# A change to a kernel

A Trainium2 kernel in raw Bass. Each change is traced through the code before it is run; then its result is given, and at the end why.

## The inputs

From the reference program:

~~~python
D_MODEL = 1024
BATCH = 1
SEQ = 256
DEPTH = 2
MIX_WIDTH = D_MODEL
HEAD_DIM = 64
ATTN_WIDTH = D_MODEL // 2
N_Q_HEADS = ATTN_WIDTH // HEAD_DIM
N_KV_HEADS = N_Q_HEADS // 4
KV_WIDTH = N_KV_HEADS * HEAD_DIM
WINDOW = 128
BLOCK = 128
ROPE_THETA = 500000.0
ROPE_DIM = HEAD_DIM // 4
CONV_WIDTH = D_MODEL // 4
CONV_K = 3
POOL_WIDTH = D_MODEL // 4
POOL_WINDOWS = (2, 4, 8, 16)
POOL_GROUP = POOL_WIDTH // len(POOL_WINDOWS)
IN_WIDTH = ATTN_WIDTH + 2 * KV_WIDTH + 3 * CONV_WIDTH + POOL_WIDTH
IN_SPLITS = (ATTN_WIDTH,
             ATTN_WIDTH + KV_WIDTH,
             ATTN_WIDTH + 2 * KV_WIDTH,
             ATTN_WIDTH + 2 * KV_WIDTH + CONV_WIDTH,
             ATTN_WIDTH + 2 * KV_WIDTH + 2 * CONV_WIDTH,
             ATTN_WIDTH + 2 * KV_WIDTH + 3 * CONV_WIDTH)
PEER_HEADS = 8
PEER_NKEYS = 128
PEER_EXPERTS = PEER_NKEYS * PEER_NKEYS
PEER_QDIM = 256
PEER_TOPK = 16
PEER_CHUNK = 128
EPS = 1e-6
MASK_VALUE = -1e30
RMS_EPS = 1e-6
Q_BLOCK = 128
def setup_inputs(seed=0):
    out = dict(first_inputs(seed))
    for name, value in second_inputs(seed + 1).items():
        if name != "x":
            out[name + "_2"] = value
    return out
def setup_inputs(seed=0):
    import zlib
    import numpy as np
    out = dict(_drawn_inputs(seed))
    spreads = {}
    factors = {'norm1_g': 3.192,
     'norm2_g': 20.043,
     'q_norm_g': 8.0,
     'k_norm_g': 8.0,
     'attn_sink': 8.0,
     'mla_q_norm_2': 5.907,
     'mla_kv_norm_2': 2.963,
     'pool_scale': 2.942,
     'rel_bias_2': 3.349,
     'norm_mix_post_2': 6.021,
     'norm_mlp_pre_2': 5.667,
     'norm_mlp_post_2': 6.268,
     'diff_lambda_2': 6.849,
     'diff_subln_2': 8.0}
    for name, (base, spread) in spreads.items():
        noise = np.random.default_rng([zlib.crc32(name.encode()), seed]).standard_normal(out[name].shape)
        drawn = base * np.exp(spread * noise) if base else spread * noise
        out[name] = __import__('jax').numpy.asarray(drawn.astype(out[name].dtype))
    for name, factor in factors.items():
        out[name] = (out[name] * factor).astype(out[name].dtype)
    return out
~~~

## The kernel

This version passes the check below. Parts that the changes do not touch are left out, as marked.

~~~python
from contextlib import ExitStack
from itertools import groupby
import numpy as np
import concourse.bass as bass
from concourse import mybir
F32 = mybir.dt.float32
F32R = mybir.dt.float32r
I32 = mybir.dt.int32
U32 = mybir.dt.uint32
ALU = mybir.AluOpType
ACT = mybir.ActivationFunctionType
X = mybir.AxisListType.X
# ... lines 13 to 15 left out
T = S // P
# ... lines 17 to 59 left out
        self.full, self.free, self.per_full = full, free, per_full
        self.at, self.per, self.base, self.nth = {}, {}, {}, {}
        n, base = len(full), 0
        for block, names in uses.items():
            layers = names if isinstance(names, tuple) else (names,) * DEPTH
            self.base[block], self.per[block] = base, len(layers[-1]) // n
            for l, uses_l in enumerate(layers):
                assert len(uses_l) % n == 0, (block, len(uses_l), n)
                for i, name in enumerate(uses_l):
                    assert self.at.setdefault((block, name), i % n) == i % n, (block, name)
                    self.nth[block, l, name] = base + i // n + 1
                base += len(uses_l) // n
    def buf(self, block, name):
        return self.at[block, name]
    def count(self, block, l, name):
        if isinstance(l, int):
            return self.nth[block, l, name]
        return l * self.per[block] + self.nth[block, 0, name]
    def free_at(self, block, l, name):
        return self.free[self.buf(block, name)], self.count(block, l, name)
    def full_at(self, block, l, name, more=0):
        return self.full[self.buf(block, name)], (self.count(block, l, name) + more) * self.per_full
    def emptied_at(self, block, l, name):
        return self.free[self.buf(block, name)], self.count(block, l, name) + 1
    def full_sem(self, block, name):
        return self.full[self.buf(block, name)]
    def free_sem(self, block, name):
        return self.free[self.buf(block, name)]
class Signal:
    def __init__(self, sem, a=0, b=0, step=1, primed=0):
        self.sem, self.step, self.primed = sem, step, primed
        self.per = {"a": a, "b": b}
        self.base = {"a": 0, "b": DEPTH * a}
    def at(self, block, l, k):
        return self.sem, (self.base[block] + l * self.per[block] + k) * self.step + self.primed
    def two_before(self, block, l, k):
        return self.sem, self.base[block] + l * self.per[block] + k
class Region:
    def __init__(self, tensor, start=0):
        self.t, self.at = tensor, start
    def take(self, *shape):
        n = int(np.prod(shape))
        v = self.t[:, self.at:self.at + n]
        self.at += n
        if len(shape) == 2:
            v = v.rearrange("p (a b) -> p a b", a=shape[0])
        elif len(shape) == 3:
            v = v.rearrange("p (a b c) -> p a b c", a=shape[0], b=shape[1])
        elif len(shape) == 4:
            v = v.rearrange("p (a b c d) -> p a b c d", a=shape[0], b=shape[1], c=shape[2])
        return v
def spread(ap, axis, n):
    v = ap.unsqueeze(axis)
    shape = list(v.shape)
    shape[axis] = n
    return v.broadcast_to(shape)
SLABS_A = [f"in{i}" for i in range(4)] + ["out0", "out1"] + [f"wq{i}" for i in range(4)]
SLABS = {
    "a": (["ada2", "ada3"] + SLABS_A, SLABS_A),
    "b": ["dq", "dk", "dv", "mq", "mk", "mv", "misc"] + [f"g{i}" for i in range(6)]
         + [f"br{c}" for c in range(NB)] + ["wo0", "wo1"] + [f"up{i}" for i in range(8)]
         + [f"dn{i}" for i in range(8)],
}
ACCS_A = [f"in{i}" for i in range(4)] + [f"sc{i}" for i in range(4)]
ACCS_A += ["out0", "out1", "wq0", "s0", "wq1", "s1", "wq2", "s2", "wq3", "s3"]
ACCS = {
    "a": (["ada2", "ada3", "ada0", "ada1"] + ACCS_A, ACCS_A),
    "b": ["dq", "dk", "sc0", "dv", "sc1", "mq", "sc2", "mk", "sc3", "mv", "sc4", "misc0", "sc5", "misc1",
          "g0", "uq0", "uq1", "g1", "ukv0", "ukv1", "g2", "sc6", "g3", "sc7", "g4", "sc8", "g5", "sc9"]
         + [f"br{c}_{n}" for c in range(NB) for n in range(GC)] + ["wo0", "wo1"]
         + [f"up{i}" for i in range(8)] + ["dn0", "dn1"],
}
TURNS_A = ["h1_0", "h1_1", "keys", "q0", "q1", "k", "pool0", "pool1"] + [f"pv{g}" for g in range(4)]
TURNS_END = ["h2_0", "h2_1", "pairs0", "pairs1"]
TURNS = {
    "a": (TURNS_A + ["mix0", "mix1", "gain2", "shift2"] + TURNS_END,
          ["gain1", "shift1"] + TURNS_A[:8] + ["gain2", "shift2"] + TURNS_A[8:] + ["mix0", "mix1"] + TURNS_END),
    "b": [f"h_{i}" for i in range(2)] + [f"pv{g}" for g in range(4)] + ["cq", "ckv", "pv4", "pv5"]
         + [f"qm{i}" for i in range(4)] + [f"km{i}" for i in range(4)] + ["pv6", "pv7", "pv8", "bt0", "bt1", "pv9"]
         + [f"bt{i}" for i in range(2, 6)] + [f"mx_{i}" for i in range(4)] + [f"hm_{i}" for i in range(2)],
}
MLP = SLABS["b"][-16:]
PROJ = SLABS["b"][:13]
LATE = SLABS["b"][13:18]
TURNED = ("dq", "dk", "mq", "mk")
def slab_widths(block, name):
    if block == "a":
        return KD * 256 if name == "in3" else 4096
    return {"misc": KD * 416}.get(name, 4096)
PACKED = {"a": [f"ada{i}" for i in range(12)] + SLABS_A, "b": SLABS["b"]}
PACK_AT = {}
for _block in PACKED:
    PACK_AT[_block], _at = {}, 0
    for _name in PACKED[_block]:
        PACK_AT[_block][_name] = _at
        _at += slab_widths(_block, _name)
PROBS = {
    "a": ["h1_2", "h1_3"] + [f"pt{g}_{i}" for g in range(4) for i in range(2)] + ["h2_2", "h2_3"],
    "b": ["h_2", "h_3"] + [f"pt{g}_{i}" for g in range(10) for i in range(2)] + ["hm_2", "hm_3"],
}
STEMS = ("wo", "dn")
SQUARES = [(0, "x0"), (0, "x1"), (0, "x2"), (1, "t0"), (1, "t1"), (1, "x0"), (1, "x1"), (1, "x2"), (DEPTH, "t0"), (DEPTH, "t1")]
for _l in range(DEPTH):
    SQUARES += [(DEPTH + _l, n) for n in ("wo0", "m0", "wo1", "m1", "dn0")]
    SQUARES += [(DEPTH + _l + 1, "t0")] if _l + 1 < DEPTH else []
    SQUARES += [(DEPTH + _l, "dn1")]
    SQUARES += [(DEPTH + _l + 1, "t1")] if _l + 1 < DEPTH else []
SQUARES_AT = {k: i + 1 for i, k in enumerate(SQUARES)}
ROOTS_A = [(0, "h1"), (0, "qk"), (0, "x1"), (0, "x2"), (1, "t0"), (1, "t1"), (1, "qk"), (1, "x1"), (1, "x2")]
ROOTS = {k: i + 1 for i, k in enumerate(
    ROOTS_A + SQUARES[8:10] + [k for l in range(DEPTH) for k in [(DEPTH + l, "c"), (DEPTH + l, "dh")]
                               + SQUARES[10 + 8 * l:18 + 8 * l]])}
ROOT_HEADS = {"h1": T, "qk": T * QKH, "c": 2 * T, "dh": T * DH}
DIAGONALS_A = [(0, "x1"), (0, "x2"), (1, "t0"), (1, "t1"), (1, "x1"), (1, "x2")]
GAINS_A = [(0, 2), (1, 1), (1, 2)]
X_PARTS = [k for k in SQUARES if k[1][:2] not in ("wo", "dn")]
X_PARTS_AT = {k: i + 1 for i, k in enumerate(X_PARTS)}
SLAB_ENDS = {
    "a": {},
    "b": {"misc": "misc1", "br0": "br0_1", "br1": "br1_1", "br2": "br2_1", "dn7": "dn1"},
}
def two_blocks(nc, io, out):
    ctx = ExitStack()
    with ctx:
        def sem(name):
            return ctx.enter_context(nc.semaphore(name))
        def sb(name, shape, dt=F32):
# ... lines 187 to 227 left out
        qk_ready = Signal(sem("qk_ready"), a=1, b=4)
# ... lines 229 to 507 left out
        def qpair(t, j):
            return z[:, t, j * P:j * P + P]
# ... lines 510 to 783 left out
        def _(pe):
# ... lines 785 to 845 left out
            def turn(block, l, use, blocks, rows=P):
                ring, bank = turned_bank(block, use)
                pe.wait_ge(*ring.free_at(block, l, use))
                for i, src in enumerate(blocks):
                    ins = pe.transpose(bank[0:rows, i * P:i * P + P], src, ident[:])
                ins.then_inc(ring.full_sem(block, use), 1)
            def turn_rows(block, l, prefix, src, chunks=KD):
                for g in range(chunks // 2):
                    turn(block, l, f"{prefix}{g}",
                         [src[:, t, (2 * g + c) * P:(2 * g + c + 1) * P] for c in range(2) for t in range(T)])
            def turn_halves(block, l, prefix, k):
                for g in range(4):
                    if g % 2 == 0:
                        pe.wait_ge(*h_ready.at(block, l, k + g // 2))
                    turn(block, l, f"{prefix}{g}",
# ... lines 861 to 895 left out
            def wait_turned(block, l, *uses):
                for u in uses:
                    pe.wait_ge(*(probs if u in PROBS[block] else turns).emptied_at(block, l, u))
            def score(block, l, g):
                d = group(block, g)
                use = f"sc{g}"
                pe.wait_ge(*accs.free_at(block, l, use))
                b = accs.buf(block, use)
                for hh in range(2):
                    for t in range(T):
                        ins = pe.matmul(acc[:, b, 2 * hh + t, :], d["q"](hh, t), d["k"](hh), start=True, stop=True)
                ins.then_inc(accs.full_sem(block, use), 1)
# ... lines 908 to 925 left out
                    pe.wait_ge(*probs.emptied_at(block, l, f"pt{g}_{hh}"))
                    for t in range(T):
                        for kt in range(2):
                            u = 2 * hh + t
                            ins = pe.matmul(turn_ps[:, b, u * P:u * P + d["dv"]], pt[:, u, kt, :], d["v"](hh, kt),
                                            start=(kt == 0), stop=(kt == 1))
                ins.then_inc(turns.full_sem(block, use), 1)
            for r in (accs, turns, probs):
                for f in r.free:
                    pe.sem_inc(f, 1)
            pe.sem_inc(gates_full.sem, 2)
            pe.sem_inc(gates_kept.sem, 2)
            for l in range(DEPTH):
                def ada_added(s, dst):
                    pe.wait_ge(ada_sum, s + 1)
                    pe.matmul(dst, ones, ada_acc[:, s % 2], start=True, stop=True).then_inc(ada_out, 1)
                if l == 0:
                    for i in (2, 3, 0):
                        use = f"ada{i}"
                        pe.wait_ge(*accs.free_at("a", l, use))
                        dst = acc_nat(accs.buf("a", use))[:, 0, :]
                        if i == 2:
                            pe.wait_ge(c_ready, 1)
                        if i:
                            pe.wait_ge(*slabs.full_at("a", l, use))
                            w = w8("a", use)
                        else:
                            pe.wait_ge(start_slab, 32)
                            w = lambda k: start_w[:, k, :]
                        for k in range(KD):
                            pe.matmul(dst, cbc[:, k, :], w(k), start=(k == 0), stop=False)
                        if i == 2:
                            pe.wait_ge(tiles_clear, 1)
                            pe.wait_ge(start_bias, 16)
                        pe.matmul(dst, ones, bias0[:, 512 * i:512 * i + 512], start=False, stop=True)\
                            .then_inc(accs.full_sem("a", use), 1)
                    pe.wait_ge(ada_sum, 1)
                    pe.wait_ge(*accs.free_at("a", l, "ada1"))
                    pe.matmul(acc_nat(accs.buf("a", "ada1"))[:, 0, :], ones, ada_acc[:, 0], start=True, stop=True)\
                        .then_inc(accs.full_sem("a", "ada1"), 1)
                    pe.wait_ge(consts_in, 16 * N_CONSTS)
                    turn_halves("a", l, "h1_", 1)
                else:
                    turn_scaled(l, "h1_", ("t0", "t1"))
                wait_turned("a", l, "h1_0", "h1_1", "h1_2", "h1_3")
                gemm_nat("a", l, "in0")
                pe.wait_ge(*params.at("a", l, params.per["a"]))
                turn("a", l, "keys", [keys0[:, f, :] for f in range(2)])
                w = w8("a", "in1")
                pe.wait_ge(*slabs.full_at("a", l, "in1"))
                pe.wait_ge(*accs.free_at("a", l, "in1"))
                b = accs.buf("a", "in1")
                for t in range(T):
                    for k in range(KD):
                        pe.matmul(acc[:, b, t, :], hT[:, k, t * P:t * P + P], w(k, 0, 256),
                                  start=(k == 0), stop=(k == KD - 1))
                for j in range(2):
                    ins = columns_T(acc[:, b, 2 + j, :], w, hT, 256 + j * P)
                ins.then_inc(accs.full_sem("a", "in1"), 1)
                if l == 0:
# ... lines 986 to 991 stand in the diff
                b = accs.buf("a", "in3")
                for t in range(T):
                    for k in range(KD):
# ... lines 995 to 1006 stand in the diff
                for g in range(4):
                    r = 64 * (g % 2)
                    for kt in range(T):
# ... lines 1010 to 1016 stand in the diff
                pe.sem_inc(passed["pe"], 1)
                pooled = turn_ps[:, turns.buf("a", "pool1"), :].rearrange("p (c s) -> p c s", c=2)
                for g in range(4):
                    r = 64 * (g % 2)
                    ins = pe.matmul(pooled[r:r + 64, g // 2, :], pool_wt[r:r + 64, g // 2, :],
                                    plT[r:r + 64, g // 2, :], start=True, stop=True)
                ins.then_inc(turns.full_sem("a", "pool1"), 1)
                if l == 0:
                    pe.wait_ge(ada_kept, 2)
                else:
                    turn_vector(l, "gain2", gain2)
                for g in range(4):
                    turn_probs("a", l, g)
                    if g + 2 < 4:
                        score("a", l, g + 2)
                    if l and g == 1:
                        turn_vector(l, "shift2", mod[:, 3])
                    values("a", l, g)
                if l == 0:
                    ada_added(3, prob_ps[:, 0])
                    ada_added(4, prob_ps[:, 1])
                pe.wait_ge(*mix_ready.at("a", l, 1))
                turn_rows("a", l, "mix", oa, chunks=4)
                wait_turned("a", l, "mix0", "mix1")
                pe.wait_ge(*conv_ready.at("a", l, 1))
                pe.wait_ge(*turns.emptied_at("a", l, "pool1"))
                gemm_nat("a", l, "out0", lhs=mixT)
                if l == 0:
                    pe.wait_ge(ada_kept, 4)
                    ada_added(5, prob_ps[:, 0])
                    ada_added(6, prob_ps[:, 1])
                w = w8("a", "out1")
                pe.wait_ge(*slabs.full_at("a", l, "out1"))
                pe.wait_ge(*accs.free_at("a", l, "out1"))
                for t in range(T):
                    for k in range(KD):
                        ins = pe.matmul(acc_nat(accs.buf("a", "out1"))[:, t, :], mixT[:, k, t * P:t * P + P], w(k),
                                        start=(k == 0), stop=(k == KD - 1))
                    ins.then_inc(accs.full_sem("a", "out1") if t else first_rows.sem, 1)
                if l == 0:
                    pe.wait_ge(ada_kept, 6)
                    turn_vector(l, "gain2", gain2)
                    turn_vector(l, "shift2", mod[:, 3])
                turn_scaled(l, "h2_", ("x1", "x2"))
                wait_turned("a", l, "h2_0", "h2_1", "h2_2", "h2_3", "keys")
                def queries(h, f):
                    c, odd = divmod(h, 2)
                    use, j = f"wq{c}", 2 * odd + f
                    if j == 0:
                        pe.wait_ge(*slabs.full_at("a", l, use))
                    if c and j < 3:
                        pe.wait_ge(*pq_part.at("a", l, 3 * (c - 1) + j + 1))
                    else:
                        pe.wait_ge(*accs.free_at("a", l, use))
                    columns_T(acc[:, accs.buf("a", use), 2 * f + odd, :], w8("a", use), hT, j * P)\
                        .then_inc(wq_part.sem if j < 3 else accs.full_sem("a", use), 1)
                def route(h, f):
                    c, odd = divmod(h, 2)
                    use, j = f"s{c}", 2 * odd + f
# ... lines 1076 to 1117 left out
                def turn_pairs():
                    pe.wait_ge(*pairs_ready.at("a", l, 1))
                    pe.wait_ge(*picked.at("a", l, POOLC))
                    turn("a", l, "pairs0", [pairs[:, i, t, :] for i in range(2) for t in range(T)])
                    pe.wait_ge(*pairs_ready.at("a", l, 2))
                    turn("a", l, "pairs1", [pairs[:, 2, t, :] for t in range(T)])
# ... lines 1124 to 1222 left out
            for l in range(DEPTH):
# ... lines 1224 to 1229 left out
                score("b", l, 0)
# ... lines 1231 to 1233 left out
                score("b", l, 1)
# ... lines 1235 to 1237 left out
                score("b", l, 2)
# ... lines 1239 to 1241 left out
                score("b", l, 3)
# ... lines 1243 to 1246 left out
                score("b", l, 4)
# ... lines 1248 to 1251 left out
                score("b", l, 5)
                proj_nat(l, "misc1", "misc", 384, 32, again=True)
                pe.wait_ge(*qk_ready.at("b", l, 1))
                turn("b", l, "cq", [bt2[:, t, c * P:c * P + P] for c in range(2) for t in range(T)])
                pe.wait_ge(*qk_ready.at("b", l, 2))
                turn("b", l, "ckv", [bt[:, t, 0:P] for t in range(T)])
# ... lines 1258 to 1282 left out
                pe.wait_ge(*qk_ready.at("b", l, 3))
                for i in range(4):
                    turn("b", l, f"qm{i}", [qn[:, t, (2 * i + c) * LQ:(2 * i + c + 1) * LQ] for c in range(2) for t in range(T)],
                         rows=LQ)
                pe.wait_ge(*qk_ready.at("b", l, 4))
                for i in range(4):
                    turn("b", l, f"km{i}", [kf[:, t, (2 * i + c) * LQ:(2 * i + c + 1) * LQ] for c in range(2) for t in range(T)],
                         rows=LQ)
                wait_turned("b", l, "km2", "km3")
                score("b", l, 6)
                proj_nat(l, "g3", "g3")
                turn_probs("b", l, 6)
                score("b", l, 7)
# ... lines 1296 to 1298 left out
                score("b", l, 8)
# ... lines 1300 to 1302 left out
                score("b", l, 9)
                values("b", l, 8)
                def turn_branch(c):
                    pe.wait_ge(*mix_ready.at("b", l, c + 1))
                    for i in range(2):
                        turn("b", l, f"bt{2 * c + i}", [ob[:, t, c * BW + (2 * i + q) * P:c * BW + (2 * i + q + 1) * P]
                                                       for q in range(2) for t in range(T)])
                def mixed_turned(first):
                    pe.wait_ge(*mix_ready.at("b", l, 4 + first // 2))
                    for g in (first, first + 1):
                        turn("b", l, f"mx_{g}", [bn[:, t, (2 * g + c) * P:(2 * g + c + 1) * P] for c in range(2) for t in range(T)])
# ... lines 1314 to 1472 left out
        def _(act):
# ... lines 1474 to 1478 left out
            def keep_acc(block, l, use, *pairs):
                act.wait_ge(*accs.full_at(block, l, use))
                for dst, src in pairs[:-1]:
                    act.copy(dst, src)
                act.copy(*pairs[-1]).then_inc(accs.free_sem(block, use), 1)
            def nat(block, use, n=512):
                return acc_nat(accs.buf(block, use), n)
            def whole(block, use):
                return acc[:, accs.buf(block, use)]
# ... lines 1488 to 1512 left out
            def exps(block, l, g):
                act.wait_ge(*sm_ready.at(block, l, g + 1))
                s = sm_of(block)
                if block == "a":
                    act.activation(esink[:, g % 2], esink[:, g % 2], ACT.Exp)
                for u in range(4):
                    ins = act.activation(s[:, g % 2, u], s[:, g % 2, u], ACT.Exp, bias=nm[:, g % 2, u:u + 1],
                                         accum_out=den[:, g % 2, u:u + 1])
                ins.then_inc(p_ready.sem, 1)
            act.wait_ge(c_in, 16)
            act.activation(csg, cT, ACT.Exp, scale=-1.0).then_inc(c_exp, 1)
            act.wait_ge(tiles_clear, 1)
            load(start_bias, bias0[0:1], io["b_ada"][0:1, 0:2048])
            load(gains_in.sem, gain1, wide(io["norm1_g"][0], D))
            load(consts_in, small[:, 64:168], io["k_small"])
            load(consts_in, ident[:], io["k_ident"])
            load(consts_in, posi.bitcast(I32), io["pos_turned"])
            load(consts_in, iota[:], io["k_iota"])
            def small_params(l):
                pr = params.sem
                load(pr, qg, wide(io["q_norm_g"][l], HD))
                load(pr, kg, wide(io["k_norm_g"][l], HD))
                load(pr, sinks, wide(io["attn_sink"][l], 8))
                with nc.allow_non_contiguous_dma(reason="a vector with one element a partition"):
                    for k in range(3):
                        load(pr, conv_w[:, :, k], io["conv_w"][l][k].rearrange("(c p) -> p c", p=P))
                    load(pr, pool_s, io["pool_scale"][l].rearrange("(c p) -> p c", p=P))
            def wide_params(l):
                pr = params.sem
                pw = io["pool_w"][l].rearrange("(a b) c e -> b c a e", b=2)
                for b in range(2):
                    load(pr, pool_wt[64 * b:64 * b + 64], pw[b])
                load(pr, window, io["k_window"])
                load(pr, pool_m.rearrange("p t g s -> p (t g s)"), io["k_pool"])
            def ada_copied(s, dst, src):
                act.wait_ge(ada_out, s)
                act.copy(dst, src).then_inc(ada_kept, 1)
            for l in range(DEPTH):
                load(params.sem, keys0, io["peer_keys"][l].rearrange("f k d -> k f d"))
                if l == 0:
                    small_params(0)
                for g in (0, 2):
                    if l == 0:
                        keep_turned(act, "a", l, f"h1_{g}", hT[:, 2 * g:2 * g + 2, :])
                    else:
                        act.wait_ge(*turns.emptied_at("a", l, "shift1"))
                        keep_scaled(act, l, "h1_", g)
                if l == 0:
                    act.wait_ge(angle_ready, 1)
                    act.activation(sinA.rearrange("p t e -> p (t e)"), redu[:, 0:16], ACT.Sin)
                    act.activation(sinB.rearrange("p t e -> p (t e)"), redu[:, 16:48], ACT.Sin)
                    act.activation(cosA.rearrange("p t e -> p (t e)"), absr[:, 0:16], ACT.Sin)
                    act.activation(cosB.rearrange("p t e -> p (t e)"), absr[:, 16:48], ACT.Sin).then_inc(trig_done, 1)
                    wide_params(0)
                    load(gains_in.sem, gain2, wide(io["norm2_g"][0], D))
                keep_acc("a", l, "in0", *((z[:, t, 0:QW].rearrange("p (j hh e) -> p hh j e", hh=2, j=4),
                                           nat("a", "in0")[:, t].rearrange("p (hh j e) -> p hh j e", hh=2, j=4))
                                          for t in range(T)))
                keep_turned(act, "a", l, "keys", keysT.rearrange("p f k -> p (f k)"), n=2 * P)
                keep_acc("a", l, "in1", (z[:, :, 512:768], whole("a", "in1")[:, 0:2]),
                         (zT[:, 0:2], whole("a", "in1")[:, 2:4]))
                if l == 0:
# ... lines 1575 to 1587 stand in the diff
                    ins = act.activation(mixT[:, 6 + c, :], pooled[:, c], ACT.Copy, scale=pool_s[:, c:c + 1])
                ins.then_inc(turns.free_sem("a", "pool1"), 1)
                if l:
                    keep_turned(act, "a", l, "gain2", gainT, n=KD)
                exps("a", l, 1)
                for g in range(4):
                    keep_probs(act, "a", l, g, 0)
                    if l and g == 1:
                        keep_turned(act, "a", l, "shift2", shiftT, n=KD)
                    if g + 2 < 4:
                        act.wait_ge(*turns.full_at("a", l, f"pv{g}"))
                        exps("a", l, g + 2)
                if l == 0:
                    for s in (3, 4):
                        ada_copied(s, mod_flat[:, 512 * ADA_ORDER[s]:512 * ADA_ORDER[s] + 512], prob_ps[:, (s - 1) % 2])
                keep_turned(act, "a", l, "mix0", mixT[:, 0:2])
                if l == 0:
                    for s in (5, 6):
                        ada_copied(s, mod_flat[:, 512 * ADA_ORDER[s]:512 * ADA_ORDER[s] + 512], prob_ps[:, (s - 1) % 2])
                x_squares((l, "x0"), [(x[:, t, 0:512], sq[:, 0, t:t + 1]) for t in range(T)],
                          sm.rearrange("p a b s -> p (a b s)"))
                for t in range(T):
                    x_squares((l, f"x{t + 1}"), [(x[:, t, 512:1024], sq[:, 1, t:t + 1])],
                              sm.rearrange("p a b s -> p (a b s)"))
                    root_on_diagonal_a(l, f"x{t + 1}", t)
                if l == 0:
                    act.wait_ge(*turns.emptied_at("a", l, "shift2"))
                for g in (0, 2):
                    keep_scaled(act, l, "h2_", g)
                act.wait_ge(*probs.emptied_at("a", l, "h2_3"))
                act.drain()
                act.copy(hTr[:, 0], hT[:]).then_inc(htr_hi.sem, 1)
                def wq_kept(h, f):
                    c, odd = divmod(h, 2)
                    use, j = f"wq{c}", 2 * odd + f
                    act.wait_ge(*(wq_part.at("a", l, 3 * c + j + 1) if j < 3 else accs.full_at("a", l, use)))
                    act.copy(pqT[:, c % 2, j], whole("a", use)[:, 2 * f + odd])\
                        .then_inc(pq_part.sem if j < 3 else accs.free_sem("a", use), 1)
                def s_kept(h, f):
                    c, odd = divmod(h, 2)
                    use, j = f"s{c}", 2 * odd + f
                    act.wait_ge(*(s_part.at("a", l, 3 * c + j + 1) if j < 3 else accs.full_at("a", l, use)))
                    act.copy(scores[:, :, 2 * h + f], whole("a", use)[:, 2 * f + odd].rearrange("p (t k) -> p t k", t=T))\
                        .then_inc(sk_part.sem if j < 3 else accs.free_sem("a", use), 1)
                def candidates(h):
                    act.wait_ge(*lists_ready.at("a", l, h + 1))
                    act.copy(top_f[:, :, 2 * h:2 * h + 2], top_i.bitcast(U32)[:, :, 2 * h:2 * h + 2])
                    for t in range(T):
                        first, second = top_v[:, t, 2 * h], top_v[:, t, 2 * h + 1]
                        for i, at, n in ROWS:
                            act.activation(cand[:, t, h, at:at + n], second[:, 0:n], ACT.Identity, bias=first[:, i:i + 1])
                        ins = act.activation(cand[:, t, h, 56:64], first[:, 8:16], ACT.Identity, bias=second[:, 0:1])
                    ins.then_inc(cand_ready.sem, 1)
                if l == 0:
                    load(t5_in, onehot[0:BUCKETS, :], io["k_onehot"])
                    load(t5_in, relb[0:BUCKETS, :], io["rel_bias_2"])
                    load(t5_in, flip, io["k_flip"])
                    load(t5_in, causal_a, io["k_causal"].rearrange("p t s -> p (t s)"))
                wq_kept(0, 0)
                for h in range(PH):
# ... lines 1648 to 1794 left out
            for l in range(DEPTH):
# ... lines 1796 to 1843 left out
                keep_acc("b", l, "dq", (dqT, whole("b", "dq")))
                proj_split(4)
                proj_split(5)
                keep_acc("b", l, "dk", (dkT, whole("b", "dk")))
                exps("b", l, 0)
                proj_split(6)
                proj_split(7)
                keep_acc("b", l, "dv", (dv, nat("b", "dv")))
                keep_probs(act, "b", l, 0, 0)
                exps("b", l, 1)
                proj_split(8)
                proj_split(9)
                keep_acc("b", l, "mq", (mqT, whole("b", "mq")))
                keep_probs(act, "b", l, 1, 0)
                act.wait_ge(*turns.full_at("b", l, "pv0"))
                exps("b", l, 2)
                proj_split(10)
                proj_split(11)
                keep_acc("b", l, "mk", (mkT, whole("b", "mk")))
                keep_probs(act, "b", l, 2, 0)
                exps("b", l, 3)
                proj_split(12)
                proj_split(13)
                keep_acc("b", l, "mv", (mv, nat("b", "mv")))
                keep_probs(act, "b", l, 3, 0)
                exps("b", l, 4)
                proj_split(14)
                proj_split(15)
                keep_acc("b", l, "misc0", (cc[:, :, 0:384], nat("b", "misc0", 384)))
                keep_probs(act, "b", l, 4, 0)
                exps("b", l, 5)
                keep_acc("b", l, "misc1", (cc[:, :, 384:416], nat("b", "misc1", 32)))
# ... lines 1876 to 1880 left out
                keep_acc("b", l, "uq0", (qn[:, :, 0:512], nat("b", "uq0")))
                keep_acc("b", l, "uq1", (qn[:, :, 512:768], nat("b", "uq1", 256)))
# ... lines 1883 to 1885 left out
                keep_acc("b", l, "ukv0", (kv[:, :, 0:512], nat("b", "ukv0")))
                keep_acc("b", l, "ukv1", (kv[:, :, 512:1024], nat("b", "ukv1")))
# ... lines 1888 to 1894 left out
                exps("b", l, 6)
# ... lines 1896 to 1899 left out
                exps("b", l, 7)
# ... lines 1901 to 1904 left out
                exps("b", l, 8)
# ... lines 1906 to 1924 left out
                exps("b", l, 9)
# ... lines 1926 to 1962 left out
                for i in range(16):
                    if i < 15:
                        slab_high(i + 1)
                    if i < 8:
# ... lines 1967 to 1970 left out
                        act.activation(relu_b[:, i % 2], whole("b", use), ACT.Relu).then_inc(accs.free_sem("b", use), 1)
# ... lines 1972 to 2008 left out
        def _(dve_):
# ... lines 2010 to 2070 left out
            def ada_first(s):
                for p in range(4):
                    if p == 0:
                        if s >= 3:
                            dve.wait_ge(ada_out, s - 2)
                        dve.wait_ge(bias_row_in, 16 * s)
                    ada_piece(s, p, start_pieces, ada_acc[:, s % 2], bias_row)
                dve.drain().then_inc(ada_sum, 1)
# ... lines 2079 to 2088 left out
            def masked(block, l, g):
                d, s, use = group(block, g), sm_of(block), f"sc{g}"
# ... lines 2091 to 2175 left out
                dve.drain()
                dve.tensor_tensor(absr, absr, redu, ALU.min)
                dve.drain()
                dve.tensor_scalar(absr, absr, float(np.pi / 2), None, ALU.add).then_inc(angle_ready, 1)
            dve.wait_ge(x_in, 16)
            for l in range(DEPTH):
                if l == 0:
                    mean_squares(x, hn, D).then_inc(var_ready.sem, 1)
                    dve.wait_ge(*gains_in.at("a", l, 1))
                    for i in (2, 3):
                        if i == 3:
                            dve.wait_ge(start_bias, 16)
                            for p in range(4):
                                ada_piece(0, p, start_pieces, ada_acc[:, 0], bias0[:, 512:1024])
                            dve.drain().then_inc(ada_sum, 1)
                        use, cols = f"ada{i}", slice(512 * i - 1024, 512 * i - 512)
                        dve.wait_ge(*accs.full_at("a", l, use))
                        dve.scalar_tensor_tensor(gain1[:, cols], acc_nat(accs.buf("a", use))[:, 0, :], 1.0, gain1[:, cols],
                                                 ALU.add, ALU.mult).then_inc(accs.free_sem("a", use), 1)
                    dve.drain()
                    dve.wait_ge(*root_at(rstd_ready, l, "h1"))
                    for t in range(T):
                        dve.scalar_tensor_tensor(hn[:, t], x[:, t], rstd[:, t:t + 1], gain1, ALU.mult, ALU.mult)
                    dve.drain()
                    for h in range(2):
                        use, cols = f"ada{h}", slice(512 * h, 512 * h + 512)
                        dve.wait_ge(*accs.full_at("a", l, use))
                        dve.tensor_tensor(hn[:, :, cols], hn[:, :, cols], spread(acc_nat(accs.buf("a", use))[:, 0, :], 1, T),
                                          ALU.add).then_inc(accs.free_sem("a", use), 1)
                        dve.drain().then_inc(h_ready.sem, 1)
                else:
                    variance((l, "t1"), False, slice(1, T))
                    gains_turned(l, 1)
                for g in (1, 3):
                    if l == 0:
                        keep_turned(dve, "a", l, f"h1_{g}", hT[:, 2 * g:2 * g + 2, :])
                    else:
                        keep_scaled(dve, l, "h1_", g)
                if l == 0:
                    angles()
                    ada_first(1)
                    ada_first(2)
                    dve.wait_ge(trig_done, 1)
                else:
                    dve.scalar_tensor_tensor(gain2, mod[:, 4], 1.0, gain2, ALU.add, ALU.mult).then_inc(gains_made, 1)
                    dve.tensor_copy(gate2, mod[:, 5])
                dve.wait_ge(*params.at("a", l, params.per["a"]))
                dve.memset(conv_u[:, :, 0:1], 0.0)
                dve.memset(conv_u[:, :, S + 1:S + 2], 0.0)
                dve.wait_ge(*accs.emptied_at("a", l, "in0"))
                dve.wait_ge(*accs.emptied_at("a", l, "in1"))
                square_means(sq_a, z[:, :, 0:QKH * HD], T * QKH, HD).then_inc(var_ready.sem, 1)
                dve.wait_ge(*root_at(rstd_ready, l, "qk"))
                heads = z[:, :, 0:QKH * HD].rearrange("p t (h e) -> p t h e", e=HD)
                for t in range(T):
                    dve.tensor_tensor(heads[:, t], heads[:, t], spread(rstd[:, t * QKH:(t + 1) * QKH], 2, HD), ALU.mult)
                dve.drain()
                for t in range(T):
                    dve.tensor_tensor(heads[:, t, 0:8], heads[:, t, 0:8], spread(qg, 1, 8), ALU.mult)
                    dve.tensor_tensor(heads[:, t, 8:10], heads[:, t, 8:10], spread(kg, 1, 2), ALU.mult)
# ... lines 2236 to 2245 stand in the diff
                    dve.tensor_tensor(conv_u[:, :, 1:S + 1], zT[:, 0:2], zT[:, 4:6], ALU.mult)
                    dve.drain()
                    for c in range(2):
                        dve.tensor_scalar(conv_a[:, c], conv_u[:, c, 0:S], conv_w[:, c, 0:1], None, ALU.mult)
                    dve.drain()
                    for k in (1, 2):
                        for c in range(2):
                            dve.scalar_tensor_tensor(conv_a[:, c], conv_u[:, c, k:k + S], conv_w[:, c, k:k + 1],
                                                     conv_a[:, c], ALU.mult, ALU.add)
                        dve.drain()
# ... lines 2256 to 2265 stand in the diff
                dve.drain().then_inc(mix_ready.sem, 1)
                keep_turned(dve, "a", l, "mix1", mixT[:, 2:4])
                if l == 0:
                    ada_first(5)
                    ada_first(6)
                    dve.wait_ge(*gains_in.at("a", l, 2))
                if l == 0:
                    dve.wait_ge(ada_kept, 6)
                    dve.scalar_tensor_tensor(gain2, mod[:, 4], 1.0, gain2, ALU.add, ALU.mult).then_inc(gains_made, 1)
                dve.wait_ge(*accs.full_at("a", l, "out0"))
                dve.tensor_tensor(hn[:, :, 0:512], acc_nat(accs.buf("a", "out0")), spread(mod[:, 2, 0:512], 1, T), ALU.mult)\
                    .then_inc(accs.free_sem("a", "out0"), 1)
                dve.drain()
                dve.tensor_tensor(x[:, :, 0:512], x[:, :, 0:512], hn[:, :, 0:512], ALU.add)
                x_done()
                for t in range(T):
                    dve.wait_ge(*(accs.full_at("a", l, "out1") if t else first_rows.at("a", l, 1)))
                    ins = dve.tensor_tensor(hn[:, t, 512:1024], acc_nat(accs.buf("a", "out1"))[:, t], mod[:, 2, 512:1024], ALU.mult)
                    if t:
                        ins.then_inc(accs.free_sem("a", "out1"), 1)
                    dve.drain()
                    dve.tensor_tensor(x[:, t, 512:1024], x[:, t, 512:1024], hn[:, t, 512:1024], ALU.add)
                    x_done()
                    variance((l, f"x{t + 1}"), True, slice(t, t + 1))
                if l == 0:
                    gains_turned(l, 2)
                else:
                    dve.wait_ge(*turns.emptied_at("a", l, "gain2"))
                    dve.wait_ge(*turns.emptied_at("a", l, "shift2"))
                for g in (1, 3):
                    keep_scaled(dve, l, "h2_", g)
                dve.wait_ge(*htr_hi.at("a", l, 1))
                dve.tensor_tensor(hTr[:, 1], hT[:], hTr[:, 0].bitcast(F32), ALU.subtract).then_inc(htr_lo.sem, 1)
                def best16(rows):
                    for s, v, i in rows:
                        dve.max(v[:, 0:8], s)
                    dve.drain()
                    for s, v, i in rows:
                        dve.max_index(i[:, 0:8], v[:, 0:8], s)
                    dve.drain()
                    for s, v, i in rows:
                        dve.match_replace(s, v[:, 0:8], s, -3.4e38)
                    dve.drain()
                    for s, v, i in rows:
                        dve.max(v[:, 8:16], s)
                    dve.drain()
                    for s, v, i in rows:
                        ins = dve.max_index(i[:, 8:16], v[:, 8:16], s)
                    return ins
                bu, tu = best_p.bitcast(U32), top_i.bitcast(U32)
                def lists(h, *fs):
                    c, odd = divmod(h, 2)
                    j = 2 * odd + fs[-1]
                    dve.wait_ge(*(sk_part.at("a", l, 3 * c + j + 1) if j < 3 else accs.emptied_at("a", l, f"s{c}")))
                    dve.sem_inc(passed["dve"], 1)
                    ins = best16([(scores[:, t, 2 * h + f], top_v[:, t, 2 * h + f], tu[:, t, 2 * h + f])
                                  for t in range(T) for f in fs])
                    if fs[-1]:
                        ins.then_inc(lists_ready.sem, 1)
                def best_of(h):
# ... lines 2326 to 2450 left out
            for l in range(DEPTH):
# ... lines 2452 to 2500 left out
                ins.then_inc(qk_ready.sem, 1)
# ... lines 2502 to 2504 left out
                ins.then_inc(qk_ready.sem, 1)
# ... lines 2506 to 2526 left out
                rotate(q4[:, :, :, NOPE:NOPE + 16], q4[:, :, :, NOPE + 16:LQ], cosB, sinB, rt).then_inc(qk_ready.sem, 1)
# ... lines 2528 to 2542 left out
                ins.then_inc(qk_ready.sem, 1)
# ... lines 2544 to 2739 left out
~~~

## The check

Each version is built for the chip and then run in the instruction-level simulator with its race detector on. The run must end, and the outputs must be finite and agree with the reference within bounds. A version can fail by a data race, a semaphore race, a deadlock, NaN or inf, wrong values, a read of memory that it has not written, or a refusal by the build. The simulator fills memory that was never written with NaN and refuses most reads of bytes that still belong to an earlier tile.

## Change 1, to the kernel above

~~~diff
--- before.py
+++ after.py
@@ -986,6 +986,13 @@
                     ada_added(1, prob_ps[:, 0])
                     ada_added(2, prob_ps[:, 1])
                 gemm_T("a", l, "in2")
+                pe.wait_ge(*qk_ready.at("a", l, 1))
+                for n in range(2):
+                    turn("a", l, f"q{n}", [qpair(t, 2 * n + c) for c in range(2) for t in range(T)])
+                turn("a", l, "k", [z[:, t, 512:640] for t in range(T)])
+                wait_turned("a", l, "q0", "q1", "k")
+                score("a", l, 0)
+                score("a", l, 1)
                 pe.wait_ge(*slabs.full_at("a", l, "in3"))
                 pe.wait_ge(*accs.free_at("a", l, "in3"))
                 w = w8("a", "in3")
@@ -995,12 +1002,6 @@
                         ins = pe.matmul(acc[:, b, t, :], hT[:, k, t * P:t * P + P], w(k, 0, 256),
                                         start=(k == 0), stop=(k == KD - 1))
                 ins.then_inc(accs.full_sem("a", "in3"), 1)
-                pe.wait_ge(*qk_ready.at("a", l, 1))
-                for n in range(2):
-                    turn("a", l, f"q{n}", [qpair(t, 2 * n + c) for c in range(2) for t in range(T)])
-                turn("a", l, "k", [z[:, t, 512:640] for t in range(T)])
-                wait_turned("a", l, "q0", "q1", "k")
-                score("a", l, 0)
                 pe.wait_ge(*accs.emptied_at("a", l, "in3"))
                 pe.wait_ge(*turns.free_at("a", l, "pool0"))
                 pooled = turn_ps[:, turns.buf("a", "pool0"), :].rearrange("p (c s) -> p c s", c=2)
@@ -1010,7 +1011,6 @@
                         ins = pe.matmul(pooled[r:r + 64, g // 2, :], z[:, kt, 768 + 64 * g:832 + 64 * g],
                                         pool_m[:, kt, g, :], start=(kt == 0), stop=(kt == 1))
                 ins.then_inc(turns.full_sem("a", "pool0"), 1)
-                score("a", l, 1)
                 pe.wait_ge(*turns.emptied_at("a", l, "pool0"))
                 pe.sem_inc(passed["pe"], 1)
                 pe.wait_ge(*turns.free_at("a", l, "pool1"))
@@ -1575,13 +1575,13 @@
                     for s in (1, 2):
                         ada_copied(s, mod_flat[:, 512 * ADA_ORDER[s]:512 * ADA_ORDER[s] + 512], prob_ps[:, (s - 1) % 2])
                 keep_acc("a", l, "in2", (zT[:, 2:6], whole("a", "in2")))
-                keep_acc("a", l, "in3", (z[:, :, 768:1024], whole("a", "in3")[:, 0:2]))
                 keep_turned(act, "a", l, "q0", qT[:, 0:2])
                 if l == 0:
                     keep_turned(act, "a", l, "q1", qT[:, 2:4])
                 keep_turned(act, "a", l, "k", kT, n=S)
+                exps("a", l, 0)
+                keep_acc("a", l, "in3", (z[:, :, 768:1024], whole("a", "in3")[:, 0:2]))
                 keep_turned(act, "a", l, "pool0", plT)
-                exps("a", l, 0)
                 act.wait_ge(*turns.full_at("a", l, "pool1"))
                 pooled = turn_ps[:, turns.buf("a", "pool1"), :].rearrange("p (c s) -> p c s", c=2)
                 for c in range(2):
@@ -2236,10 +2236,7 @@
                 dve.drain()
                 rt = [rope_t[:, i].rearrange("p t (h e) -> p t h e", e=8) for i in range(4)]
                 rotate(heads[:, :, :, 0:8], heads[:, :, :, 8:16], cosA, sinA, rt).then_inc(qk_ready.sem, 1)
-                if l == 0:
-                    ada_first(3)
-                    ada_first(4)
-                else:
+                if l:
                     keep_turned(dve, "a", l, "q1", qT[:, 2:4])
                 def convolved():
                     dve.wait_ge(*accs.emptied_at("a", l, "in2"))
@@ -2256,10 +2253,14 @@
                     dve.tensor_tensor(mixT[:, 4:6], conv_a, zT[:, 2:4], ALU.mult).then_inc(conv_ready.sem, 1)
                 masked("a", l, 0)
                 masked("a", l, 1)
+                if l == 0:
+                    ada_first(3)
                 for g in range(4):
                     sums("a", l, g)
                     if g + 2 < 4:
                         masked("a", l, g + 2)
+                        if l == 0 and g == 1:
+                            ada_first(4)
                     elif g == 2:
                         convolved()
                     attended("a", l, g)
~~~

### Trace

1. Diff, hunk by hunk.
   - PE, after `gemm_T("a", l, "in2")`: the `qk_ready` wait, turns q0, q1 and k, `wait_turned`, `score 0` and `score 1` now stand before the `in3` gemm.
   - PE, after `in3`: the old copy of that block, with `score 0`, goes.
   - PE, after pool0: the old `score("a", l, 1)` goes.
   - ACT: `keep_acc in3` moves behind q0, q1, k and `exps 0`; `exps 0` now precedes pool0.
   - DVE: at l == 0 `ada_first(3)` and `ada_first(4)` leave the spot after `rotate`; q1 is kept there only for l > 0.
   - DVE: `ada_first(3)` lands after `masked 1`, `ada_first(4)` after `masked 3` (g == 1).
   No hunk touches `ACCS_A`, `TURNS_A` or the ring class.

2. Turned banks. `TURNS_A` still reads keys, q0, q1, k, pool0, pool1, and PE still issues in that order. At l == 0 ACT keeps q0, q1, k in issue order, and at l == 1 DVE keeps q1 after `rotate`. Does `wait_turned("q0","q1","k")` depend on `in3`? ACT reaches q0 after `keep_acc in2`, whose gemm precedes the block. No dependence, so these turns complete.

3. Heads of `z`. `qk_ready` follows `rotate`, which needs in0 and in1 emptied, not in3. The turns read z columns 0:640, and in3 writes 768:1024. The two ranges are disjoint.

4. Accumulator ring: how many buffers? The ring asserts `len(uses_l) % n == 0` per layer. `ACCS["a"]` has 22 names in layer 0 (4 ada + 18) and 18 in layer 1, so n is 1 or 2. With n = 2, layer 0 positions are: ada2 0, ada3 1, ada0 2, ada1 3, in0 4, in1 5, in2 6, in3 7, sc0 8, sc1 9. Buffer is i % 2 and count is i // 2 + 1:
   - buffer 0: ada2 1, ada0 2, in0 3, in2 4, sc0 5.
   - buffer 1: ada3 1, ada1 2, in1 3, in3 4, sc1 5.
   `free_at` waits for `free[buf] >= count`, and `pe.sem_inc(f, 1)` primes each free semaphore at 1.

5. `score("a", 0, 0)`: waits free[0] >= 5. The value is 1 plus releases by ada2, ada0, in0 and in2, giving 5. ACT's `keep_acc in2` comes before q0, so this wait is met and sc0 is issued.

6. `score("a", 0, 1)`: can its wait be met? It executes `pe.wait_ge(*accs.free_at("a", 0, "sc1"))`, free[1] >= 5. Releases so far: ada3 and ada1 by DVE, in1 by ACT. The value is 1 + 3 = 4. The fifth unit comes only from in3's release, `keep_acc("a", l, "in3", ...)` on ACT, which first waits `full_at in3`.

7. Who raises in3's full? `ins.then_inc(accs.full_sem("a", "in3"), 1)` on PE, now after both scores in program order. PE stands at the wait of step 6 and cannot reach that matmul. Could ACT get by on another full value? in3 on buffer 1 has count 4, and only three earlier uses of buffer 1 exist, so full lacks its fourth contribution. ACT therefore blocks after `exps 0`. DVE finishes `masked 0` and stands in `masked 1`, which needs sc1's scores. None of the three can move.

8. Does n = 1 rescue it? Then sc0's count is 9 and demands that all eight earlier uses, in3 included, are freed. PE would stop one call earlier. The ring's construction is in left-out lines, but both values allowed by the asserts give a stop. In the printed lines, every release of buffer 1 is tied to a use name.

9. Remaining places. Might a race precede the stop? `exps 0` writes sm and esink after `sm_ready`, as a chained wait. The unreached `ada_first(3)` writes nothing. In the printed prefix the q/k reads follow `emptied_at` waits. The moved `in3` copy, which originally preceded q0, has no reader before PE's pool0 matmul, also unreached. The Trainium skill states that engines run separate instruction streams synchronised by semaphores, so no other engine can run PE's in3 ahead of its blocked wait.

10. Forecast: in layer 0 PE waits for buffer 1 to be freed by in3, while in3's matmuls sit behind that wait on the same queue. The cycle holds on every schedule and needs no hidden line beyond the ring's size. A hang is expected, met before any value reaches an output.

Verdict before the run: it deadlocks (chance of passing: 3 in 100).

### Result

The version deadlocked.

~~~text
DeadlockException: Deadlock detected!
simulate(): machine quiescent with 37 timeline(s) still parked — deadlock:
  core 0 I-10976: parked on SemWait { wait: SyncWait { sync_type: semaphore, id: 103, ant_name: Some("acc_full1"), wait_mode: sem_ge_imm, wait_value: Some(4), wait_reg: None }, receive_overhead_ns: 8 }
  core 0 I-120: parked on SemWait { wait: SyncWait { sync_type: semaphore, id: 127, ant_name: Some("ada_used"), wait_mode: sem_ge_imm, wait_value: Some(13), wait_reg: None }, receive_overhead_ns: 0 }
[cut]
~~~

## Trying a fix

Steps 6 and 7 found it: `acc_full1` at 4 is in3's full count, awaited by ACT behind `exps 0`, while PE's `sc1` needs in3 released. `ada_used` at 13 likely follows the unreached `ada_first(3)`. `ACCS_A` must list sc0 and sc1 before in3, matching the new issue order.

~~~diff
--- before.py
+++ after.py
@@ -121,5 +121,5 @@
          + [f"dn{i}" for i in range(8)],
 }
-ACCS_A = [f"in{i}" for i in range(4)] + [f"sc{i}" for i in range(4)]
+ACCS_A = ["in0", "in1", "in2", "sc0", "sc1", "in3", "sc2", "sc3"]
 ACCS_A += ["out0", "out1", "wq0", "s0", "wq1", "s1", "wq2", "s2", "wq3", "s3"]
 ACCS = {
~~~

With two buffers, sc0 waits for in1, sc1 for in2 and in3 for sc0, which `masked 0` likely releases. None needs a later matmul. Both layer totals, and the parity of out0 and later uses, stay. The remaining risks are hidden: score storage that overlaps what the in3 matmuls still read, or a load stalled because `ada_first(4)` now comes late. Neither shows in the printed lines. Chance of passing: 80 in 100.

The patched version passed the check.

The run confirms that the new list order breaks the cycle, in the simulator only, since the patched version was not run on a chip. It cures the fault and keeps both scores ahead of in3. In3's matmuls now wait for sc0's release. That `masked 0` gives this release, and that `ada_used` belongs to `ada_first(3)`, rest on left-out lines. The fix said that `ACCS_A` must list both scores before in3, which is too strict. By the ring's counts, the list order in2, sc0, in3, sc1 would also remove the cycle, since sc1 would then wait for sc0 and in3 for in2. Leaving the list alone and issuing in3 ahead of sc1 would remove it too. Neither was run.

## Why change 1 failed

The rule comes from the kernel's ring code: `count` is fixed by a name's place in `ACCS_A`, and a use that waits on `free_at` may start only when its buffer's earlier uses are freed. So, for the uses that share one buffer, PE must issue them in list order. By the ring's counts alone, uses on different buffers may change places: sc0 ahead of in3 does no harm here, but sc1 and in3 share buffer 1. The first kernel was protected because it issued in3 before sc1.

A chip would hang too: the Trainium skill, "Debugging Trainium Hangs", names unsatisfiable semaphore waits as a cause.

The trace in hindsight. The forecast was right. Steps 6 and 7 decided it, and both hold: the score's wait lacks one release, and in3's matmuls, for which that release waits, sit behind the score on PE's queue.

The result settles step 4's open buffer count: a second buffer exists, so n is 2, and the n = 1 case of step 8 falls away. Step 7's account of DVE standing in `masked 1` rests on left-out lines of `masked`; the `ada_used` wait agrees with it but does not prove it. The trace named no second fault, and the patched version's run showed none.

To carry over. When matmul groups that share a counted buffer ring are reissued in another order, compare the new issue order with the ring's name list, and compute for each early use which release supplies its last count and whether that release waits, itself or behind earlier waits on its own engine, for work that sits behind the early use on the same queue.
